# A change to a kernel

A Trainium2 kernel in Tile. Each change is traced through the code before it is run; then its result is given, and at the end why.

## The inputs

From the reference program:

~~~python
D_MODEL = 1024
BATCH = 1
SEQ = 512
DEPTH = 1
N_MEM = 256
RMS_EPS = 1e-6
GN_EPS = 1e-5
ATT_HEADS = 8
ATT_HEAD_DIM = 64
ATT_WIDTH = ATT_HEADS * ATT_HEAD_DIM
ROT_DIM = ATT_HEAD_DIM // 4
ROPE_THETA = 500000.0
DILATED_PATTERNS = ((128, 1), (512, 4), (2048, 16))
RET_HEADS = 4
RET_HEAD_DIM = 128
RET_WIDTH = RET_HEADS * RET_HEAD_DIM
RET_CHUNK = 128
RET_ROPE_THETA = 10000.0
MIX_WIDTH = ATT_WIDTH + RET_WIDTH
IN_PROJ_WIDTH = 3 * ATT_WIDTH + 4 * RET_WIDTH
XATT_HEADS = 4
XATT_HEAD_DIM = D_MODEL // XATT_HEADS
FFN_HIDDEN = -(-(8 * D_MODEL) // (3 * 256)) * 256
kernel_name = "hymba_dilated_retention_hybrid_layer"
_drawn_inputs = setup_inputs
def setup_inputs(seed: int = 0) -> dict:
    key = jax.random.key(seed)
    ks = jax.random.split(key, 20)
    def w(k, shape, fan_in):
        return jax.random.normal(k, shape, jnp.float32) * (fan_in ** -0.5)
    def gain(k, n):
        return 1.0 + 0.05 * jax.random.normal(k, (DEPTH, n), jnp.float32)
    return {
        "x": jax.random.normal(ks[0], (BATCH, SEQ, D_MODEL), jnp.float32),
        "mem": jax.random.normal(ks[1], (BATCH, N_MEM, D_MODEL), jnp.float32),
        "pre_mix_g": gain(ks[2], D_MODEL),
        "post_mix_g": gain(ks[3], D_MODEL),
        "w_in": w(ks[4], (DEPTH, D_MODEL, IN_PROJ_WIDTH), D_MODEL),
        "attn_gn_g": gain(ks[5], ATT_WIDTH),
        "ret_gn_g": gain(ks[6], RET_WIDTH),
        "w_out": w(ks[7], (DEPTH, MIX_WIDTH, D_MODEL), MIX_WIDTH),
        "pre_mem_g": gain(ks[8], D_MODEL),
        "post_mem_g": gain(ks[9], D_MODEL),
        "mem_norm_g": gain(ks[10], D_MODEL),
        "w_q_mem": w(ks[11], (DEPTH, D_MODEL, D_MODEL), D_MODEL),
        "w_kv_mem": w(ks[12], (DEPTH, D_MODEL, 2 * D_MODEL), D_MODEL),
        "w_o_mem": w(ks[13], (DEPTH, D_MODEL, D_MODEL), D_MODEL),
        "pre_ffn_g": gain(ks[14], D_MODEL),
        "post_ffn_g": gain(ks[15], D_MODEL),
        "w_gate_up": w(ks[16], (DEPTH, D_MODEL, 2 * FFN_HIDDEN), D_MODEL),
        "w_down": w(ks[17], (DEPTH, FFN_HIDDEN, D_MODEL), FFN_HIDDEN),
    }
def setup_inputs(seed=0):
    import zlib
    import numpy as np
    out = dict(_drawn_inputs(seed))
    spreads = {}
    factors = {'ret_gn_g': 2.731}
    for name, (base, spread) in spreads.items():
        noise = np.random.default_rng([zlib.crc32(name.encode()), seed]).standard_normal(out[name].shape)
        drawn = base * np.exp(spread * noise) if base else spread * noise
        out[name] = __import__('jax').numpy.asarray(drawn.astype(out[name].dtype))
    for name, factor in factors.items():
        out[name] = (out[name] * factor).astype(out[name].dtype)
    return out
~~~

## The kernel

This version passes the check below. Parts that the changes do not touch are left out, as marked.

~~~python
import math
from contextlib import ExitStack
import numpy as np
import concourse.bass as bass
import concourse.tile as tile
from concourse import mybir
from concourse.masks import make_identity
from concourse._compat import with_exitstack
F32 = mybir.dt.float32
F32R = mybir.dt.float32r
BF16 = mybir.dt.bfloat16
I32 = mybir.dt.int32
AF = mybir.ActivationFunctionType
ALU = mybir.AluOpType
AX = mybir.AxisListType
P = 128
D = 1024
S = 512
NM = 256
KT = D // P
TB = S // P
AH, AD = 8, 64
RH, RD = 4, 128
ROT = 16
XH, XD = 4, 256
FF = 2816
FT = FF // P
EPS = 1e-6
GN_EPS = 1e-5
PATTERNS = ((128, 1), (512, 4), (2048, 16))
NEG = -1.0e30
@with_exitstack
def hybrid_layer(ctx, tc, t, out):
    nc = tc.nc
    cp = ctx.enter_context(tc.tile_pool(name="cp", bufs=1))
    up = ctx.enter_context(tc.tile_pool(name="up", bufs=23))
    wk = ctx.enter_context(tc.tile_pool(name="wk", bufs=4))
    sm = ctx.enter_context(tc.tile_pool(name="sm", bufs=4))
    psp = ctx.enter_context(tc.tile_pool(name="psp", bufs=8, space=bass.MemoryType.PSUM))
    cnt = [0]
    def uname(p):
        cnt[0] += 1
        return f"{p}{cnt[0]}"
    def bank(name):
        return psp.tile([P, 512], F32, tag="ps", name=uname(name))
    def unit(name, dt=F32):
        return up.tile([P, 2048], dt, tag="u", name=uname(name))
    def pair(name):
        return unit(name + "h", F32R), unit(name + "l", F32R)
    def work(name):
        return wk.tile([P, 512], F32, tag="w2k", name=uname(name))
    def row(name):
        return wk.tile([P, D], F32, tag="w4k", name=uname(name), bufs=2)
    def junk():
        return wk.tile([P, D], BF16, tag="junk", name=uname("junk"), bufs=1)
    def small(shape, name):
        big = math.prod(shape[1:]) > 8
        return sm.tile(shape, F32, tag="big" if big else "tiny", name=uname(name), bufs=2 if big else 32)
    def cut(pr, *idx):
        return pr[0][idx], pr[1][idx]
    def part(pr, c0, n):
        return pr[0][:, c0:c0 + n], pr[1][:, c0:c0 + n]
    def mm3(o, sta, mov, start, stop):
        (sh, sl), (mh, ml) = sta, mov
        nc.tensor.matmul(o, lhsT=sh, rhs=mh, start=start, stop=False)
        nc.tensor.matmul(o, lhsT=sh, rhs=ml, start=False, stop=False)
        nc.tensor.matmul(o, lhsT=sl, rhs=mh, start=False, stop=stop)
    def split(src, hi, lo, scale=None):
        if scale is None:
            nc.scalar.copy(hi, src)
            nc.vector.tensor_sub(lo, src, hi.bitcast(F32))
        else:
            nc.scalar.mul(hi, src, scale)
            nc.vector.scalar_tensor_tensor(lo, src, scale, hi.bitcast(F32), op0=ALU.mult, op1=ALU.subtract)
    chunks = [(name, i) for name, idx in (
        ("w_in", range(14)), ("w_kv", range(8)), ("w_out", (2, 3, 0, 1)), ("w_q", range(4)), ("w_o", range(4)),
        ("w_gu", range(FT)), ("w_dn", range(FT // 2))) for i in idx]
    loaded = {}
    def load(pieces=1, swap=False):
        key = chunks.pop(0)
        src = t[key[0]][key[1]]
        raw = unit("raw")
        w = pair("w")
        n = 2048 // pieces
        for i in range(pieces):
            c = slice(i * n, (i + 1) * n)
            nc.sync.dma_start(raw[:, c], src[:, c])
        n = 2048 // max(2, pieces)
        for i in range(max(2, pieces)):
            c = slice(i * n, (i + 1) * n)
            if swap and i == 0:
                nc.vector.tensor_copy(w[0][:, c], raw[:, c])
                nc.vector.tensor_sub(w[1][:, c], raw[:, c], w[0][:, c].bitcast(F32))
            else:
                split(raw[:, c], w[0][:, c], w[1][:, c])
        loaded[key] = w
    def take(name, i, ahead=2):
        while (name, i) not in loaded:
            load()
        while chunks and len(loaded) - 1 < ahead:
            load()
        return loaded.pop((name, i))
    def ahead(name, i):
        while (name, i) in chunks:
            load()
    def rsqrt(v, n, name, e=None):
        e = e or nc.vector
        y = small([P, n], name + "y")
        w = small([P, n], name + "w")
        if n == 1:
            nv = small([P, 1], name + "n")
            e.tensor_scalar(y.bitcast(I32), v.bitcast(I32), -0.5, 1597463007.0, op0=ALU.mult, op1=ALU.add)
            e.tensor_scalar_mul(nv, v, -0.5)
            for _ in range(3):
                e.tensor_scalar(w, y, y, nv, op0=ALU.mult, op1=ALU.mult)
                e.tensor_scalar(y, w, 1.5, y, op0=ALU.add, op1=ALU.mult)
            return y
        nc.vector.tensor_scalar(y.bitcast(I32), v.bitcast(I32), -0.5, 1597463007.0, op0=ALU.mult, op1=ALU.add)
        for _ in range(3):
            nc.vector.tensor_mul(w, y, y)
            nc.vector.scalar_tensor_tensor(w, w, -0.5, v, op0=ALU.mult, op1=ALU.mult)
            nc.vector.scalar_tensor_tensor(y, w, 1.5, y, op0=ALU.add, op1=ALU.mult)
        return y
    def row_rstd(rows, n, width, name, eps=EPS, e=None):
        ss = small([P, n], name + "s")
        for i, r in enumerate(rows):
            nc.scalar.activation(junk()[:, :width], r, AF.Square, accum_out=ss[:, i:i + 1])
        v = small([P, n], name + "v")
        (e or nc.vector).tensor_scalar(v, ss, 1.0 / width, eps, op0=ALU.mult, op1=ALU.add)
        return rsqrt(v, n, name, e)
    def load_rows(name):
        x = [unit("x") for _ in range(2)]
        for i in range(2):
            nc.sync.dma_start(x[i].rearrange("p (b d) -> p b d", b=2),
                              t["x"][i * 256:(i + 1) * 256, :].rearrange("(b p) d -> p b d", p=P))
        return [x[b // 2][:, (b % 2) * D:(b % 2 + 1) * D] for b in range(TB)]
    def load_gain(name):
        g = wk.tile([P, D], F32, tag="g", name=uname("g"), bufs=2)
        src = t[name]
        nc.sync.dma_start(g, bass.AP(tensor=src.tensor, offset=src.offset, ap=[[0, P], [1, D]]))
        return g
    def bcast_row(col, n, dst):
        ps = bank("bc")
        for b in range(n):
            dg = wk.tile([P, P], F32, tag="diag", name=uname("diag"), bufs=1)
            nc.vector.tensor_scalar_mul(dg, ident, col[:, b:b + 1])
            nc.tensor.matmul(ps[:, b * P:(b + 1) * P], lhsT=ones, rhs=dg, start=True, stop=True)
        nc.vector.tensor_copy(dst, ps[:, :n * P])
    gT = cp.tile([P, 3, KT], F32, name="gT")
    nc.scalar.dma_start(gT, t["gT"])
    hT = [pair("hT") for _ in range(2)]
    def hx(k, c0, n):
        return part(hT[k // 4], (k % 4) * S + c0, n)
    def load_xT(k, between=None):
        raw = work("xraw")
        nc.sync.dma_start(raw, t["xT"][:, k, :])
        if between:
            between()
        split(raw, *hx(k, 0, S), gT[:, 0, k:k + 1])
    ident = cp.tile([P, P], F32, name="ident")
    ones = cp.tile([P, P], F32, name="ones")
    nc.gpsimd.memset(ones, 1.0)
    make_identity(nc, ident)
    nc.scalar.mul(junk()[:, :1], ones[:, :1], ones[:, :1])
    load_xT(0, lambda: load(4, True))
    load_xT(1)
    load_xT(2)
    load_xT(3)
    load(2)
    for k in range(4, KT):
        load_xT(k)
    load()
    x = load_rows("x")
    load()
    w_rqk = [take("w_in", i, 0) for i in range(4)]
    rope = unit("rope").rearrange("p (c s) -> p c s", c=4)
    nc.sync.dma_start(rope, t["rope"])
    warm = bank("warm")
    for _ in range(10):
        nc.tensor.matmul(warm[:, :P], lhsT=ones, rhs=ones, start=True, stop=True)
    rqT, rkT = unit("rqT"), unit("rkT")
    pss = [bank("rqk") for _ in range(8)]
    def rqk(f, k):
        w = w_rqk[k // 2]
        mm3(pss[f], part(w, (k % 2) * D + f * P, P), hx(k, 0, S), k == 0, k == KT - 1)
    for k in range(4):
        for f in range(8):
            rqk(f, k)
    ahead("w_in", 4)
    rstd0 = row_rstd(x, TB, D, "r0")
    rbc = None
    for f in range(8):
        for k in range(4, KT):
            rqk(f, k)
        ps = pss[f]
        if rbc is None:
            sc = work("sc")
            nc.scalar.copy(sc, ps)
            ps = sc
            pss[0] = None
            rbc = work("rbc")
            bcast_row(rstd0, TB, rbc)
            for i in range(4):
                nc.gpsimd.tensor_mul(rope[:, i, :], rope[:, i, :], rbc)
        dst = (rqT if f % 2 == 0 else rkT)[:, (f // 2) * S:(f // 2 + 1) * S]
        t1, t2 = work("t1"), work("t2")
        nc.vector.tensor_mul(t1, ps, rope[:, 0, :])
        nc.vector.tensor_mul(t2[0:64], ps[64:128], rope[64:128, 1, :])
        nc.vector.tensor_mul(t2[64:128], ps[0:64], rope[0:64, 1, :])
        nc.gpsimd.tensor_add(dst, t1, t2)
    w_rqk.clear()
    def tok_proj(c0, name, evict):
        ws = []
        def one(b):
            if b == 0:
                ws[:] = [take("w_in", c0, 1), take("w_in", c0 + 1, 2)]
            ps = bank(name)
            for k in range(KT):
                mm3(ps, hx(k, b * P, P), part(ws[k // 4], (k % 4) * 512, 512), k == 0, k == KT - 1)
            if b == TB - 1:
                ws.clear()
            evict(b, ps)
        return [lambda b=b: one(b) for b in range(TB)]
    rv, rg = unit("rv"), unit("rg")
    def evict_rv(b, ps):
        nc.scalar.mul(rv[:, b * 512:(b + 1) * 512], ps, rstd0[:, b:b + 1])
    def evict_rg(b, ps):
        nc.scalar.activation(rg[:, b * 512:(b + 1) * 512], ps, AF.Silu, scale=rstd0[:, b:b + 1])
    for f in tok_proj(4, "rv", evict_rv):
        f()
    rtab = unit("rtab")
    nc.sync.dma_start(rtab[:, :2 * 512], t["rtab"])
    decay, xi = (rtab[:, i * 512:(i + 1) * 512].rearrange("p (h s) -> p h s", h=RH) for i in range(2))
    zeta = cp.tile([P, RH], F32, name="zeta")
    nc.sync.dma_start(zeta, t["zeta"])
    lmask = cp.tile([P, S], F32, name="lmask")
    nc.sync.dma_start(lmask, t["lmask"])
# ... lines 238 to 241 left out
    def yx(k, c0, n):
        return part(yT[k // 4], (k % 4) * S + c0, n)
    def y_transposed(src, k):
        if k // 4 not in yT:
            yT[k // 4] = pair("yT")
        ps = bank("yt")
        for b in range(TB):
            c = b * 512 + (k % 4) * P
            nc.tensor.transpose(ps[:, b * P:(b + 1) * P], src[:, c:c + P], ident)
        split(ps, *yx(k, 0, S), gT[:, 2, k:k + 1])
    inn, key, state = {}, {}, {}
    def ret_inner(h):
        u = unit("ret")
        inn[h] = u
        ps, kt = bank("inn"), bank("kt")
        for c in range(TB):
            s0 = slice(h * S + c * P, h * S + (c + 1) * P)
            nc.tensor.matmul(ps[:, c * P:(c + 1) * P], lhsT=rkT[:, s0], rhs=rqT[:, s0], start=True, stop=True)
        for c in range(TB - 1):
            nc.tensor.transpose(kt[:, c * P:(c + 1) * P], rkT[:, h * S + c * P:h * S + (c + 1) * P], ident)
        nc.vector.tensor_mul(u[:, :512].rearrange("p (c s) -> p c s", c=TB), ps.rearrange("p (c s) -> p c s", c=TB),
                             decay[:, h, None, :].to_broadcast([P, TB, P]))
        nc.scalar.mul(u[:, 512:896], kt[:, :384], zeta[:, h:h + 1])
        nc.gpsimd.tensor_mul(u[:, 896:1280].rearrange("p (c s) -> p c s", c=TB - 1),
                             rqT[:, h * S + P:(h + 1) * S].rearrange("p (c s) -> p c s", c=TB - 1),
                             xi[:, h, None, :].to_broadcast([P, TB - 1, P]))
    def ret_state(h):
        u = inn[h]
        ps = bank("rs")
        for c in range(TB - 1):
            nc.tensor.matmul(ps[:, c * P:(c + 1) * P], lhsT=u[:, 512 + c * P:512 + (c + 1) * P],
                             rhs=rv[:, c * 512 + h * RD:c * 512 + (h + 1) * RD], start=True, stop=True)
        r = u[:, 1280:1664]
        nc.scalar.copy(r[:, :P], ps[:, :P])
        gamma = math.exp(P * math.log(1.0 - 2.0 ** (-5.0 - h)))
        for c in range(1, TB - 1):
            nc.vector.scalar_tensor_tensor(r[:, c * P:(c + 1) * P], r[:, (c - 1) * P:c * P], gamma,
                                           ps[:, c * P:(c + 1) * P], op0=ALU.mult, op1=ALU.add)
# ... lines 280 to 283 left out
        mv = small([P, TB, 2], "rmv")
# ... lines 285 to 307 left out
    def ret_out(h):
        y_transposed(rg, 4 + h)
# ... lines 310 to 313 left out
    def split_q(f, v):
        for i, (h, g) in enumerate(((ha, hb), (hb, ha))):
            o = qk[f][:, i * S:(i + 1) * S]
            nc.scalar.copy(o[h], v[h])
            nc.vector.tensor_sub(o[g], v[h], o[h].bitcast(F32))
    def split_k(f, v):
        for i, (h, g) in enumerate(((ha, hb), (hb, ha))):
            o = qk[f][:, (2 + i) * S:(3 + i) * S]
            l = kl[f // 2][:, (f % 2) * 2 * S + i * S:(f % 2) * 2 * S + (i + 1) * S]
            nc.scalar.copy(o[h], v[h])
            nc.vector.tensor_sub(l[h], v[h], o[h].bitcast(F32))
            nc.scalar.copy(o[g], o[h].bitcast(F32))
            nc.gpsimd.tensor_copy(l[g], l[h].bitcast(F32))
    hr = ROT // 2
    swap = [*range(hr, ROT), *range(hr), *range(ROT, 32)]
    late = []
    def flush():
        while late:
            fn, f, v = late.pop()
            fn(f, v)
    def head_proj(c0, store, name):
        ws = {}
        def one(f):
            if f % 2 == 0:
                ws[0] = take("w_in", c0 + f // 2)
            w = ws[0]
            ps = bank(name)
            for k in range(KT):
                mm3(ps, part(w, k * 256 + (f % 2) * P, P), hx(k, 0, S), k == 0, k == KT - 1)
            t1, t2 = work("t1"), work("t2")
            nc.vector.tensor_mul(t1, ps, rope[:, 2, :])
            nc.vector.stream_shuffle(t2, ps, swap)
            e = nc.vector if f == 3 else nc.gpsimd
            e.tensor_mul(t2, t2, rope[:, 3, :])
            e.tensor_add(t1, t1, t2)
            flush()
            late.append((store, f, t1))
        return [lambda f=f: one(f) for f in range(4)]
    def av_block(b, h0=0, n=AH):
        c = (b % 2) * 1024 + h0 * P
        return av[b // 2][:, c:c + n * P]
    def evict_av(b, ps):
        o = av_block(b).rearrange("p (h t d) -> p h t d", h=AH, t=2)
        v = ps.rearrange("p (h d) -> p h d", h=AH)
        nc.scalar.mul(o[:, :, 0, :], v, rstd0[:, b:b + 1])
        nc.vector.scalar_tensor_tensor(o[:, :, 1, :], v, rstd0[:, b:b + 1], o[:, :, 0, :].bitcast(F32),
                                       op0=ALU.mult, op1=ALU.subtract)
# ... lines 361 to 396 left out
        hi, lo = pair("pT")
# ... lines 398 to 404 left out
        for i, (c0, n) in enumerate(((0, 512), (512, 384), (1024, 384))):
            split(bk[i][:, :n], hi[:, c0:c0 + n], lo[:, c0:c0 + n])
        pTs[h] = hi, lo
    def att_values(h):
        pr, hh = h // 2, h % 2
        rows = slice(hh * 64, hh * 64 + 64)
        ps = bank("oT")
        u = pTs.pop(h)
        for kb, (c0, n, q0) in enumerate(pcol):
            for i in range(2):
                nc.tensor.matmul(ps[:, q0:q0 + n], lhsT=av_block(kb, h, 1), rhs=u[i][:, c0:c0 + n],
                                 start=kb == 0 and i == 0, stop=kb == TB - 1 and i == 1)
        if hh == 0:
            oTb[pr] = work("ot")
        ol = work("ol")
        nc.scalar.copy(ol[ha], ps[hb])
        nc.vector.tensor_add(oTb[pr][rows], ps[ha], ol[ha])
    def att_norm(pr):
        ot = oTb.pop(pr)
        l = lsum.pop(pr)
        ps = bank("otr")
        for b in range(TB):
            nc.tensor.transpose(ps[:, b * P:(b + 1) * P], ot[:, b * P:(b + 1) * P], ident)
        sq = work("sq")
        nc.scalar.activation(sq, ps, AF.Square)
        ss = small([P, TB, 2], "ass")
        nc.vector.tensor_reduce(ss, sq.rearrange("p (b h d) -> p b h d", b=TB, h=2), axis=AX.X, op=ALU.add)
        l2 = small([P, TB, 2], "al2")
        nc.vector.tensor_mul(l2, l, l)
        nc.vector.tensor_scalar_mul(l2, l2, EPS)
        v = small([P, TB * 2], "avv")
        nc.vector.scalar_tensor_tensor(v.rearrange("p (b h) -> p b h", b=TB), ss, 1.0 / AD, l2,
                                       op0=ALU.mult, op1=ALU.add)
        rs = rsqrt(v, TB * 2, "ar").rearrange("p (b h) -> p b h", b=TB)
        y = ya.rearrange("p (b q h d) -> p b q h d", b=TB, q=4, h=2)[:, :, pr]
        nc.vector.tensor_tensor(y,
                                ps.rearrange("p (b h d) -> p b h d", b=TB, h=2),
                                rs[:, :, :, None].to_broadcast([P, TB, 2, AD]), op=ALU.mult)
    def att_out(pr):
        y_transposed(ya, pr)
    mem = {}
    def mem_prepare():
        raw = unit("memTr").rearrange("p (k s) -> p k s", k=KT)
        nc.sync.dma_start(raw, t["memT"])
        m = pair("memT")
        for k in range(KT):
            split(raw[:, k, :], *part(m, k * NM, NM), gT[:, 1, k:k + 1])
        mem["T"] = m
        mem["k"], mem["v"] = pair("kT"), pair("vm")
    def mem_stats():
        mrow = unit("mrow").rearrange("p (b d) -> p b d", b=2)
        nc.sync.dma_start(mrow, t["mem"].rearrange("(b p) d -> p b d", p=P))
        mem["r"] = row_rstd([mrow[:, b, :] for b in range(2)], 2, D, "rm")
        mem["bc"] = cp.tile([P, NM], F32, name="mbc")
        bcast_row(mem["r"], 2, mem["bc"])
    def mem_keys(f):
        if f % 2 == 0:
            mem["w"] = take("w_kv", f // 2, 1)
        ps = bank("mk")
        for k in range(KT):
            mm3(ps[:, :NM], part(mem["w"], k * 256 + (f % 2) * P, P), part(mem["T"], k * NM, NM), k == 0, k == KT - 1)
        kf = work("kf")
        nc.vector.tensor_mul(kf[:, :NM], ps[:, :NM], mem["bc"])
        hi, lo = part(mem["k"], f * NM, NM)
        nc.scalar.copy(hi, kf[:, :NM])
        nc.gpsimd.tensor_sub(lo, kf[:, :NM], hi.bitcast(F32))
    def mem_values(c, b):
        if b == 0:
            mem["w"] = [take("w_kv", 4 + 2 * c + i, i) for i in range(2)]
        ps = bank("mv")
        for k in range(KT):
            mm3(ps, part(mem["T"], k * NM + b * P, P), part(mem["w"][k // 4], (k % 4) * 512, 512), k == 0, k == KT - 1)
        vf = work("vf")
        nc.scalar.mul(vf, ps, mem["r"][:, b:b + 1])
        hi, lo = part(mem["v"], b * D + c * 512, 512)
        nc.scalar.copy(hi, vf)
        nc.gpsimd.tensor_sub(lo, vf, hi.bitcast(F32))
    aq = head_proj(8, split_q, "aq")
    ak = head_proj(10, split_k, "ak")
    ret_inner(0)
# ... lines 485 to 489 left out
    rest = aq + ak
    for step in ((ret_outer, 0), None, (ret_state, 1), (ret_inner, 2), None, (ret_outer, 1), (ret_state, 2), None,
                 (ret_inner, 3), (ret_outer, 2), None, (ret_state, 3), None, (ret_outer, 3)):
        if step:
            step[0](step[1])
# ... lines 495 to 508 left out
    def filler(n=1):
        for _ in range(n):
            if fill:
                fill.pop(0)()
    for i in range(AH):
        if i != 1:
            att_transposes(i)
        if i:
            filler()
        if i % 2 == 0 and i >= 2:
            att_norm(i // 2 - 1)
        if i + 2 < AH:
# ... lines 521 to 524 left out
            filler()
        att_values(i)
    x = load_rows("x")
    g1 = load_gain("post_mix_g")
    ret_out(0)
    att_norm(3)
    ret_out(1)
    filler()
    ret_out(2)
    ret_out(3)
    for p in range(3):
        att_out(p)
    ahead("w_out", 2)
    filler(9)
    att_out(3)
    w_out = {c: take("w_out", c, 0) for c in (2, 3, 0, 1)}
    def residual(pss, b, g, e=None, cuts=((0, 512), (512, 512))):
        e = e or nc.vector
        ss = small([P, len(cuts)], "ps")
        z = row("z")
        v = small([P, 1], "pv")
        for i, (c0, n) in enumerate(cuts):
            c = slice(c0, c0 + n)
            ps = pss[c0 // 512][:, c0 % 512:c0 % 512 + n]
            nc.scalar.activation(junk()[:, :n], ps, AF.Square, accum_out=ss[:, i:i + 1])
            e.tensor_scalar(v, ss[:, i:i + 1], 1.0 / D, v if i else EPS, op0=ALU.mult, op1=ALU.add)
            nc.vector.tensor_mul(z[:, c], ps, g[:, c])
        rs = rsqrt(v, 1, "pr", e)
        for c0, n in cuts:
            c = slice(c0, c0 + n)
            nc.vector.scalar_tensor_tensor(x[b][:, c], z[:, c], rs, x[b][:, c], op0=ALU.mult, op1=ALU.add)
    def normed(b, g, e=None):
        rs = row_rstd([x[b]], 1, D, "nr", e=e)
        h = row("h")
        nc.vector.scalar_tensor_tensor(h, x[b], rs, g, op0=ALU.mult, op1=ALU.mult)
        return h
    def transposed(src, dst, nt, c0):
        for half in range(2):
            ps = bank("tp")
            for j in range(4):
                k = half * 4 + j
                nc.tensor.transpose(ps[:, j * P:(j + 1) * P], src[:, k * P:(k + 1) * P], ident)
            d = [a.rearrange("p (k s) -> p k s", s=nt)[:, half * 4:half * 4 + 4, c0:c0 + P] for a in dst(half)]
            split(ps.rearrange("p (k s) -> p k s", k=4), *d)
    order = (4, 5, 6, 7, 0, 1, 2, 3)
    def out_proj(bs, lhs, ws, ks, name, outer, mid=None):
        pss = {b: [bank(name) for _ in range(2)] for b in bs}
        def one(b, n, i):
            k = ks[i]
            mm3(pss[b][n], lhs(k, b), part(ws[k // 2], (k % 2) * D + n * 512, 512), i == 0, i == KT - 1)
        for c in range(outer):
            for b in bs:
                for n in range(2):
                    for i in (2 * c, 2 * c + 1):
                        one(b, n, i)
        for b in bs:
            for n in range(2):
                if mid and (b, n) == (bs[-1], 1 if len(bs) == 1 else 0):
                    mid()
                for i in range(2 * outer, KT):
                    one(b, n, i)
        return pss
    def y_lhs(k, b):
        return yx(k, b * P, P)
    g2 = load_gain("pre_mem_g")
    HT = 2
    h2 = {}
    def mix_half(hf, mid=None):
        bs = (2 * hf, 2 * hf + 1)
        pss = out_proj(bs, y_lhs, w_out, order, "o1", 2, mid)
        hs = []
        for b in bs:
            e = nc.gpsimd if b == 3 else nc.vector
            residual(pss[b], b, g1, e)
            hs.append(normed(b, g2, e))
        return hs
    def to_half(hs, hf, store):
        p = pair("hh")
        for i, h in enumerate(hs):
            transposed(h, lambda half: p, 256, i * P)
        store[hf] = p
    hs0 = mix_half(0)
    hs1 = mix_half(1, lambda: to_half(hs0, 0, h2))
    w_out.clear()
    wq = [take("w_q", c, 0) for c in range(4)]
    qT, pT, oT = {}, {}, {}
    def query(hf, f):
        if f == 0:
            qT[hf] = pair("qT")
        ps = bank("q")
        for k in range(KT):
            mm3(ps[:, :256], part(wq[f // 2], k * 256 + (f % 2) * P, P), part(h2[hf], k * 256, 256), k == 0, k == KT - 1)
        split(ps[:, :256], *part(qT[hf], f * 256, 256))
    xs = XD ** -0.5
    pms = {}
    def x_scores(b):
        hf, c0 = b // 2, (b % 2) * P
        pm = row("pm")
        l = small([P, XH], "xl")
        mx = small([P, XH], "xm")
        nm = small([P, XH], "xn")
        rl = small([P, XH], "xr")
        kT = mem["k"]
        for hp in range(2):
            ps = bank("xs")
            for h in (2 * hp, 2 * hp + 1):
                for d in range(2):
                    f = 2 * h + d
                    mm3(ps[:, (h % 2) * NM:(h % 2 + 1) * NM], part(qT[hf], f * 256 + c0, P), part(kT, f * NM, NM),
                        d == 0, d == 1)
            c = slice(2 * hp, 2 * hp + 2)
            nc.vector.tensor_reduce(mx[:, c], ps.rearrange("p (h m) -> p h m", h=2), axis=AX.X, op=ALU.max)
            nc.vector.tensor_scalar_mul(nm[:, c], mx[:, c], -xs)
            for h in (2 * hp, 2 * hp + 1):
                nc.scalar.activation(pm[:, h * NM:(h + 1) * NM], ps[:, (h % 2) * NM:(h % 2 + 1) * NM], AF.Exp,
                                     bias=nm[:, h:h + 1], scale=xs, accum_out=l[:, h:h + 1])
            nc.vector.reciprocal(rl[:, c], l[:, c])
            for h in (2 * hp, 2 * hp + 1):
                m = slice(h * NM, (h + 1) * NM)
                nc.vector.tensor_scalar_mul(pm[:, m], pm[:, m], rl[:, h:h + 1])
        pms[b] = pm
    def x_transposes(b):
        hf = b // 2
        if b % 2 == 0:
            pT[hf] = pair("xpT")
        transposed(pms.pop(b), lambda half: pT[hf], 256, (b % 2) * P)
    def x_values(hf):
        oT[hf] = pair("oTx")
        v = mem["v"]
        for f in range(8):
            h = f // 2
            ps = bank("xo")
            for m in range(2):
                mm3(ps[:, :256], part(v, m * D + f * P, P), part(pT[hf], (2 * h + m) * 256, 256), m == 0, m == 1)
            split(ps[:, :256], *part(oT[hf], f * 256, 256))
        del pT[hf]
    def o_lhs(k, b):
        return part(oT[b // 2], k * 256 + (b % 2) * P, P)
    for f in range(8):
        query(0, f)
# ... lines 665 to 671 left out
    query(1, 6)
    query(1, 7)
    h2.clear()
    wo = [take("w_o", c, 0) for c in range(4)]
    g3 = load_gain("post_mem_g")
    x_transposes(0)
    x_scores(2)
    x_transposes(1)
    x_scores(3)
    x_values(0)
    x_transposes(2)
    nat = tuple(range(KT))
    g4 = load_gain("pre_ffn_g")
    h3 = [pair("h3") for _ in range(2)]
    def mem_block(b, mid=None):
        residual(out_proj((b,), o_lhs, wo, nat, "o2", 0, mid)[b], b, g3, nc.gpsimd)
        return normed(b, g4, nc.gpsimd)
    def h3_block(h, b):
        transposed(h, lambda half: [a.rearrange("p (k s) -> p k s", k=4) for a in h3[half]], S, b * P)
    def to_h3(h, b):
        for half in range(2):
            ps = bank("tp")
            for j in range(4):
                k = half * 4 + j
                nc.tensor.transpose(ps[:, j * P:(j + 1) * P], h[:, k * P:(k + 1) * P], ident)
            d = [a.rearrange("p (k s) -> p k s", k=4)[:, :, b * P:(b + 1) * P] for a in h3[half]]
            split(ps.rearrange("p (k s) -> p k s", k=4), *d)
    h = mem_block(0, lambda: x_transposes(3))
    x_values(1)
    ha = mem_block(1)
# ... lines 702 to 706 left out
    def gx(k, c0, n):
        return part(h3[k // 4], (k % 4) * S + c0, n)
    def gate_up(w, pg, pu, c0, n):
        for j, ps in enumerate((pg, pu)):
            for k in range(KT):
                mm3(ps[:, c0:c0 + n], part(w, k * 256 + j * P, P), gx(k, c0, n), k == 0, k == KT - 1)
    def swish(f, pg, pu):
        sg = work("sg")
        nc.scalar.activation(sg, pg, AF.Silu)
        if f % 4 == 0:
            af.append(unit("af"))
        nc.vector.tensor_mul(af[-1][:, (f % 4) * S:(f % 4 + 1) * S], sg, pu)
    first = []
    for f in range(2):
        w, pg, pu = take("w_gu", f), bank("g"), bank("u")
        gate_up(w, pg, pu, 0, 256)
        if f == 0:
            to_h3(hb, 2)
        first.append((w, pg, pu))
    to_h3(hc, 3)
    for f, (w, pg, pu) in enumerate(first):
        gate_up(w, pg, pu, 256, 256)
        swish(f, pg, pu)
    first.clear()
    for f in range(2, FT):
        w, pg, pu = take("w_gu", f), bank("g"), bank("u")
        gate_up(w, pg, pu, 0, S)
        swish(f, pg, pu)
    g5 = load_gain("post_ffn_g")
    aT = {}
    def split_a(i):
        hi, lo = pair("a")
        for j in range(min(4, FT - 4 * i)):
            c = slice(j * S, (j + 1) * S)
            nc.scalar.copy(hi[:, c], af[i][:, c])
            nc.gpsimd.tensor_sub(lo[:, c], af[i][:, c], hi[:, c].bitcast(F32))
        aT[i] = hi, lo
    pss = [[bank("dn") for _ in range(2)] for _ in range(TB)]
    NL = 4
    halves = ((0, 512), (512, 512))
    cuts = [halves] * TB
    def down(b, c0, n, k, w):
        mm3(pss[b][c0 // 512][:, c0 % 512:c0 % 512 + n], part(aT[k // 4], (k % 4) * S + b * P, P),
            part(w, (k % 2) * D + c0, n), k == 0, k == FT - 1)
    for c in range(FT // 2 - NL):
        if c % 2 == 0:
            split_a(c // 2)
        w = take("w_dn", c)
        for b in range(TB):
            for c0, n in cuts[b]:
                for k in (2 * c, 2 * c + 1):
                    down(b, c0, n, k, w)
    for i in range(len(af)):
        if i not in aT:
            split_a(i)
    ws = [take("w_dn", c, 0) for c in range(FT // 2 - NL, FT // 2)]
    for b in range(TB):
        for c0, n in cuts[b]:
            for k in range(FT - 2 * NL, FT):
                down(b, c0, n, k, ws[k // 2 - (FT // 2 - NL)])
        residual(pss[b], b, g5, cuts=cuts[b])
        for i, (c0, n) in enumerate(cuts[b]):
            (nc.sync, nc.scalar)[i % 2].dma_start(out[b * P:(b + 1) * P, c0:c0 + n], x[b][:, c0:c0 + n])
def _constants():
    f = np.float32
    pos = np.arange(S).astype(f)
    def table(dim, theta):
        inv = (f(theta) ** (-(np.arange(0, dim, 2).astype(f) / f(dim)))).astype(f)
        ang = pos[:, None] * inv[None, :]
        return np.cos(ang).astype(f), np.sin(ang).astype(f)
    rope = np.zeros((P, 4, S), f)
    cos, sin = table(RD, 10000.0)
    rope[:64, 0], rope[64:, 0] = cos.T, cos.T
    rope[:64, 1], rope[64:, 1] = sin.T, -sin.T
    cos, sin = table(ROT, 500000.0)
    rope[:, 2] = 1.0
    for r in (0, 64):
        rope[r:r + 8, 2], rope[r + 8:r + 16, 2] = cos.T, cos.T
        rope[r:r + 8, 3], rope[r + 8:r + 16, 3] = -sin.T, sin.T
    log_g = np.log(f(1.0) - f(2.0) ** (f(-5.0) - np.arange(RH, dtype=f))).astype(f)
    n = np.arange(P, dtype=f)
    rel = n[None, None, :] - n[:, None, None]
    decay = np.where(rel >= 0, np.exp(log_g[None, :, None] * np.maximum(rel, 0)), 0) * RD ** -0.5
    xi = np.broadcast_to(np.exp(log_g[:, None] * (n + 1)), (P, RH, P))
    rtab = np.concatenate([decay.reshape(P, -1), xi.reshape(P, -1)], axis=1)
    zeta = np.exp(log_g[None, :] * (P - 1 - n[:, None])) * RD ** -0.5
    d = np.arange(P)[:, None] + (S - P) - np.arange(S)[None, :]
    cnt = sum(((d >= 0) & (d <= w) & (d % r == 0)).astype(np.int64) for w, r in PATTERNS)
    lmask = np.where(cnt > 0, np.log(np.maximum(cnt, 1)) / AD ** -0.5, NEG)
    return {"rope": rope, "rtab": np.ascontiguousarray(rtab, f), "zeta": np.ascontiguousarray(zeta, f), "lmask": np.ascontiguousarray(lmask, f)}
def _layout(inp):
    a = {k: np.asarray(v) for k, v in inp.items()}
    def cols(w, c0):
        return w[:, c0:c0 + 256].reshape(KT, P, 256).transpose(1, 0, 2).reshape(P, 2048)
    def tiles(w, ca, cb):
        return np.concatenate([w[:, ca:ca + P].reshape(KT, P, P), w[:, cb:cb + P].reshape(KT, P, P)], axis=2) \
            .transpose(1, 0, 2).reshape(P, 2048)
    def wide(w, c0, half):
        return w[half * 512:(half + 1) * 512, c0:c0 + 512].reshape(4, P, 512).transpose(1, 0, 2).reshape(P, 2048)
    def rows(w):
        n = w.shape[0] // 256
        return w.reshape(n, 2, P, w.shape[1]).transpose(0, 2, 1, 3).reshape(n, P, 2048)
    wi = a["w_in"][0]
    rqk = np.concatenate([wi[:, c0 + h * P:c0 + (h + 1) * P] for h in range(RH) for c0 in (1536, 2048)], axis=1)
    w_in = list(rows(rqk))
    for c0 in (2560, 3072):
        w_in += [wide(wi, c0, 0), wide(wi, c0, 1)]
    for c0 in (0, 512):
# ... lines 815 to 817 left out
    w_kv = [cols(kv, 256 * c) for c in range(4)]
    for c0 in (1024, 1536):
# ... lines 820 to 823 left out
    mem = a["mem"][0]
    gT = np.stack([a["pre_mix_g"][0], a["mem_norm_g"][0],
                   np.concatenate([a["attn_gn_g"][0], a["ret_gn_g"][0]])])
    return {
# ... lines 828 to 833 left out
        "post_mix_g": a["post_mix_g"], "pre_mem_g": a["pre_mem_g"], "post_mem_g": a["post_mem_g"],
        "pre_ffn_g": a["pre_ffn_g"], "post_ffn_g": a["post_ffn_g"],
    }
def kernel(**inputs):
    import concourse.bacc as _bacc
    import concourse.tile as _tile
    from concourse.bass_utils import run_bass_kernel_spmd as _run
    nc = _bacc.Bacc("TRN2", target_bir_lowering=False, num_devices=1, dynamic_dma_scratch_size=1024)
    arrays, aps = {}, {}
    for name, v in {**_layout(inputs), **_constants()}.items():
        v = np.ascontiguousarray(v)
        arrays[f"in_{name}"] = v
        aps[name] = nc.dram_tensor(f"in_{name}", v.shape, mybir.dt.from_np(v.dtype), kind="ExternalInput").ap()
    out = nc.dram_tensor("out_0", (S, D), F32, kind="ExternalOutput").ap()
    with _tile.TileContext(nc) as tc:
        hybrid_layer(tc, aps, out)
    r = _run(nc, [arrays], core_ids=[0])
    return r.results[0]["out_0"].reshape(1, S, D)
~~~

## The check

Each version is built for the chip and then run in the instruction-level simulator with its race detector on. The run must end, and the outputs must be finite and agree with the reference within bounds. A version can fail by a data race, a semaphore race, a deadlock, NaN or inf, wrong values, a read of memory that it has not written, or a refusal by the build. The simulator fills memory that was never written with NaN and refuses most reads of bytes that still belong to an earlier tile. Tile gives a tile its slot at its first write; tiles of one tag take their slots in the order in which the code first writes them, while other ready work may be reordered; a deadlock over slots is found when the kernel is built.

## Change 1, to the kernel above

~~~diff
--- before.py
+++ after.py
@@ -34,6 +34,7 @@
     nc = tc.nc
     cp = ctx.enter_context(tc.tile_pool(name="cp", bufs=1))
     up = ctx.enter_context(tc.tile_pool(name="up", bufs=23))
+    rawp = ctx.enter_context(tc.tile_pool(name="rawp", bufs=2))
     wk = ctx.enter_context(tc.tile_pool(name="wk", bufs=4))
     sm = ctx.enter_context(tc.tile_pool(name="sm", bufs=4))
     psp = ctx.enter_context(tc.tile_pool(name="psp", bufs=8, space=bass.MemoryType.PSUM))
@@ -50,7 +51,7 @@
     def work(name):
         return wk.tile([P, 512], F32, tag="w2k", name=uname(name))
     def row(name):
-        return wk.tile([P, D], F32, tag="w4k", name=uname(name), bufs=2)
+        return unit(name)[:, :D]
     def junk():
         return wk.tile([P, D], BF16, tag="junk", name=uname("junk"), bufs=1)
     def small(shape, name):
@@ -75,34 +76,47 @@
     chunks = [(name, i) for name, idx in (
         ("w_in", range(14)), ("w_kv", range(8)), ("w_out", (2, 3, 0, 1)), ("w_q", range(4)), ("w_o", range(4)),
         ("w_gu", range(FT)), ("w_dn", range(FT // 2))) for i in idx]
-    loaded = {}
-    def load(pieces=1, swap=False):
+    fetched, ready, taken = [], {}, set()
+    LOW = {"w_kv": "p", "w_out": "p"}
+    def fetch(pieces=1):
+        if not chunks:
+            return
         key = chunks.pop(0)
         src = t[key[0]][key[1]]
-        raw = unit("raw")
-        w = pair("w")
+        raw = rawp.tile([P, 2048], F32, tag="raw", name=uname("raw"))
         n = 2048 // pieces
         for i in range(pieces):
-            c = slice(i * n, (i + 1) * n)
-            nc.sync.dma_start(raw[:, c], src[:, c])
-        n = 2048 // max(2, pieces)
-        for i in range(max(2, pieces)):
-            c = slice(i * n, (i + 1) * n)
-            if swap and i == 0:
-                nc.vector.tensor_copy(w[0][:, c], raw[:, c])
-                nc.vector.tensor_sub(w[1][:, c], raw[:, c], w[0][:, c].bitcast(F32))
-            else:
-                split(raw[:, c], w[0][:, c], w[1][:, c])
-        loaded[key] = w
-    def take(name, i, ahead=2):
-        while (name, i) not in loaded:
-            load()
-        while chunks and len(loaded) - 1 < ahead:
-            load()
-        return loaded.pop((name, i))
-    def ahead(name, i):
-        while (name, i) in chunks:
-            load()
+            nc.sync.dma_start(raw[:, i * n:(i + 1) * n], src[:, i * n:(i + 1) * n])
+        fetched.append([key, raw, None, 0])
+    def piece(n=1024, first=False):
+        if not fetched:
+            return False
+        e = fetched[0]
+        if e[2] is None:
+            e[2] = pair("w")
+        key, raw, w, c0 = e
+        c = slice(c0, c0 + n)
+        if first:
+            nc.vector.tensor_copy(w[0][:, c], raw[:, c])
+        else:
+            nc.scalar.copy(w[0][:, c], raw[:, c])
+        low = nc.gpsimd if LOW.get(key[0]) == "p" else nc.vector
+        low.tensor_sub(w[1][:, c], raw[:, c], w[0][:, c].bitcast(F32))
+        e[3] += n
+        ready[key] = w
+        if e[3] == 2048:
+            fetched.pop(0)
+            fetch()
+        return True
+    def bg(n=1, ahead=2):
+        for _ in range(n):
+            if fetched and (len(ready) - (fetched[0][0] in ready) < ahead):
+                piece()
+    def take(name, i):
+        key = (name, i)
+        while key not in ready or (fetched and fetched[0][0] == key):
+            assert piece()
+        return ready.pop(key)
     def rsqrt(v, n, name, e=None):
         e = e or nc.vector
         y = small([P, n], name + "y")
@@ -134,11 +148,14 @@
             nc.sync.dma_start(x[i].rearrange("p (b d) -> p b d", b=2),
                               t["x"][i * 256:(i + 1) * 256, :].rearrange("(b p) d -> p b d", p=P))
         return [x[b // 2][:, (b % 2) * D:(b % 2 + 1) * D] for b in range(TB)]
-    def load_gain(name):
-        g = wk.tile([P, D], F32, tag="g", name=uname("g"), bufs=2)
-        src = t[name]
-        nc.sync.dma_start(g, bass.AP(tensor=src.tensor, offset=src.offset, ap=[[0, P], [1, D]]))
-        return g
+    def load_gains(*names):
+        u = unit("g")
+        out = []
+        for i, name in enumerate(names):
+            src = t[name]
+            out.append(u[:, i * D:(i + 1) * D])
+            nc.sync.dma_start(out[-1], bass.AP(tensor=src.tensor, offset=src.offset, ap=[[0, P], [1, D]]))
+        return out
     def bcast_row(col, n, dst):
         ps = bank("bc")
         for b in range(n):
@@ -151,47 +168,62 @@
     hT = [pair("hT") for _ in range(2)]
     def hx(k, c0, n):
         return part(hT[k // 4], (k % 4) * S + c0, n)
-    def load_xT(k, between=None):
-        raw = work("xraw")
-        nc.sync.dma_start(raw, t["xT"][:, k, :])
-        if between:
-            between()
-        split(raw, *hx(k, 0, S), gT[:, 0, k:k + 1])
+    xraw = {}
+    def fetch_xT(k):
+        xraw[k] = work("xraw")
+        nc.sync.dma_start(xraw[k], t["xT"][:, k, :])
+    def split_xT(k):
+        split(xraw.pop(k), *hx(k, 0, S), gT[:, 0, k:k + 1])
     ident = cp.tile([P, P], F32, name="ident")
     ones = cp.tile([P, P], F32, name="ones")
     nc.gpsimd.memset(ones, 1.0)
     make_identity(nc, ident)
     nc.scalar.mul(junk()[:, :1], ones[:, :1], ones[:, :1])
-    load_xT(0, lambda: load(4, True))
-    load_xT(1)
-    load_xT(2)
-    load_xT(3)
-    load(2)
-    for k in range(4, KT):
-        load_xT(k)
-    load()
-    x = load_rows("x")
-    load()
-    w_rqk = [take("w_in", i, 0) for i in range(4)]
+    fetch_xT(0)
+    fetch(4)
+    for k in (1, 2, 3):
+        fetch_xT(k)
+    split_xT(0)
+    fetch(2)
+    fetch_xT(4)
+    piece(512, True)
+    piece(512)
+    split_xT(1)
+    piece(512)
+    piece(512)
+    split_xT(2)
+    split_xT(3)
     rope = unit("rope").rearrange("p (c s) -> p c s", c=4)
-    nc.sync.dma_start(rope, t["rope"])
     warm = bank("warm")
     for _ in range(10):
         nc.tensor.matmul(warm[:, :P], lhsT=ones, rhs=ones, start=True, stop=True)
     rqT, rkT = unit("rqT"), unit("rkT")
     pss = [bank("rqk") for _ in range(8)]
+    w_rqk = {}
     def rqk(f, k):
-        w = w_rqk[k // 2]
-        mm3(pss[f], part(w, (k % 2) * D + f * P, P), hx(k, 0, S), k == 0, k == KT - 1)
+        mm3(pss[f], part(w_rqk[k // 2], (k % 2) * D + f * P, P), hx(k, 0, S), k == 0, k == KT - 1)
     for k in range(4):
+        if k % 2 == 0:
+            w_rqk[k // 2] = take("w_in", k // 2)
         for f in range(8):
             rqk(f, k)
-    ahead("w_in", 4)
+            if f in (1, 6):
+                bg(1)
+            elif f == 3:
+                split_xT(k + 4)
+                if k + 5 < KT:
+                    fetch_xT(k + 5)
+        if k == 1:
+            x = load_rows("x")
+            nc.sync.dma_start(rope, t["rope"])
+    w_rqk[2], w_rqk[3] = take("w_in", 2), take("w_in", 3)
     rstd0 = row_rstd(x, TB, D, "r0")
     rbc = None
     for f in range(8):
         for k in range(4, KT):
             rqk(f, k)
+        if f % 2 == 1:
+            bg(1)
         ps = pss[f]
         if rbc is None:
             sc = work("sc")
@@ -204,21 +236,23 @@
                 nc.gpsimd.tensor_mul(rope[:, i, :], rope[:, i, :], rbc)
         dst = (rqT if f % 2 == 0 else rkT)[:, (f // 2) * S:(f // 2 + 1) * S]
         t1, t2 = work("t1"), work("t2")
+        nc.scalar.copy(t2[0:64], ps[64:128])
+        nc.scalar.copy(t2[64:128], ps[0:64])
         nc.vector.tensor_mul(t1, ps, rope[:, 0, :])
-        nc.vector.tensor_mul(t2[0:64], ps[64:128], rope[64:128, 1, :])
-        nc.vector.tensor_mul(t2[64:128], ps[0:64], rope[0:64, 1, :])
+        nc.vector.tensor_mul(t2, t2, rope[:, 1, :])
         nc.gpsimd.tensor_add(dst, t1, t2)
     w_rqk.clear()
     def tok_proj(c0, name, evict):
         ws = []
         def one(b):
             if b == 0:
-                ws[:] = [take("w_in", c0, 1), take("w_in", c0 + 1, 2)]
+                ws[:] = [take("w_in", c0), take("w_in", c0 + 1)]
             ps = bank(name)
             for k in range(KT):
                 mm3(ps, hx(k, b * P, P), part(ws[k // 4], (k % 4) * 512, 512), k == 0, k == KT - 1)
             if b == TB - 1:
                 ws.clear()
+            bg(1)
             evict(b, ps)
         return [lambda b=b: one(b) for b in range(TB)]
     rv, rg = unit("rv"), unit("rg")
@@ -340,6 +374,7 @@
             ps = bank(name)
             for k in range(KT):
                 mm3(ps, part(w, k * 256 + (f % 2) * P, P), hx(k, 0, S), k == 0, k == KT - 1)
+            bg(1)
             t1, t2 = work("t1"), work("t2")
             nc.vector.tensor_mul(t1, ps, rope[:, 2, :])
             nc.vector.stream_shuffle(t2, ps, swap)
@@ -444,7 +479,7 @@
         y_transposed(ya, pr)
     mem = {}
     def mem_prepare():
-        raw = unit("memTr").rearrange("p (k s) -> p k s", k=KT)
+        raw = rawp.tile([P, KT, NM], F32, tag="raw", name=uname("memTr"))
         nc.sync.dma_start(raw, t["memT"])
         m = pair("memT")
         for k in range(KT):
@@ -452,33 +487,39 @@
         mem["T"] = m
         mem["k"], mem["v"] = pair("kT"), pair("vm")
     def mem_stats():
-        mrow = unit("mrow").rearrange("p (b d) -> p b d", b=2)
+        mrow = rawp.tile([P, 2, D], F32, tag="raw", name=uname("mrow"))
         nc.sync.dma_start(mrow, t["mem"].rearrange("(b p) d -> p b d", p=P))
         mem["r"] = row_rstd([mrow[:, b, :] for b in range(2)], 2, D, "rm")
         mem["bc"] = cp.tile([P, NM], F32, name="mbc")
         bcast_row(mem["r"], 2, mem["bc"])
     def mem_keys(f):
         if f % 2 == 0:
-            mem["w"] = take("w_kv", f // 2, 1)
+            mem["w"] = take("w_kv", f // 2)
         ps = bank("mk")
         for k in range(KT):
             mm3(ps[:, :NM], part(mem["w"], k * 256 + (f % 2) * P, P), part(mem["T"], k * NM, NM), k == 0, k == KT - 1)
+        bg(1)
         kf = work("kf")
         nc.vector.tensor_mul(kf[:, :NM], ps[:, :NM], mem["bc"])
         hi, lo = part(mem["k"], f * NM, NM)
         nc.scalar.copy(hi, kf[:, :NM])
         nc.gpsimd.tensor_sub(lo, kf[:, :NM], hi.bitcast(F32))
-    def mem_values(c, b):
-        if b == 0:
-            mem["w"] = [take("w_kv", 4 + 2 * c + i, i) for i in range(2)]
-        ps = bank("mv")
-        for k in range(KT):
-            mm3(ps, part(mem["T"], k * NM + b * P, P), part(mem["w"][k // 4], (k % 4) * 512, 512), k == 0, k == KT - 1)
-        vf = work("vf")
-        nc.scalar.mul(vf, ps, mem["r"][:, b:b + 1])
-        hi, lo = part(mem["v"], b * D + c * 512, 512)
-        nc.scalar.copy(hi, vf)
-        nc.gpsimd.tensor_sub(lo, vf, hi.bitcast(F32))
+    mvb = {}
+    def mem_values(c, half):
+        w = take("w_kv", 4 + 2 * c + half)
+        for b in range(2):
+            if half == 0:
+                mvb[b] = bank("mv")
+            for k in range(4):
+                kk = half * 4 + k
+                mm3(mvb[b], part(mem["T"], kk * NM + b * P, P), part(w, k * 512, 512), kk == 0, kk == KT - 1)
+            bg(1)
+            if half:
+                vf = work("vf")
+                nc.scalar.mul(vf, mvb[b], mem["r"][:, b:b + 1])
+                hi, lo = part(mem["v"], b * D + c * 512, 512)
+                nc.scalar.copy(hi, vf)
+                nc.gpsimd.tensor_sub(lo, vf, hi.bitcast(F32))
     aq = head_proj(8, split_q, "aq")
     ak = head_proj(10, split_k, "ak")
     ret_inner(0)
@@ -525,7 +566,7 @@
             filler()
         att_values(i)
     x = load_rows("x")
-    g1 = load_gain("post_mix_g")
+    g1, g2 = load_gains("post_mix_g", "pre_mem_g")
     ret_out(0)
     att_norm(3)
     ret_out(1)
@@ -534,10 +575,9 @@
     ret_out(3)
     for p in range(3):
         att_out(p)
-    ahead("w_out", 2)
     filler(9)
     att_out(3)
-    w_out = {c: take("w_out", c, 0) for c in (2, 3, 0, 1)}
+    w_out = {c: take("w_out", c) for c in (2, 3, 0, 1)}
     def residual(pss, b, g, e=None, cuts=((0, 512), (512, 512))):
         e = e or nc.vector
         ss = small([P, len(cuts)], "ps")
@@ -583,10 +623,10 @@
                     mid()
                 for i in range(2 * outer, KT):
                     one(b, n, i)
+                bg(1, 4)
         return pss
     def y_lhs(k, b):
         return yx(k, b * P, P)
-    g2 = load_gain("pre_mem_g")
     HT = 2
     h2 = {}
     def mix_half(hf, mid=None):
@@ -606,7 +646,7 @@
     hs0 = mix_half(0)
     hs1 = mix_half(1, lambda: to_half(hs0, 0, h2))
     w_out.clear()
-    wq = [take("w_q", c, 0) for c in range(4)]
+    wq = [take("w_q", c) for c in range(4)]
     qT, pT, oT = {}, {}, {}
     def query(hf, f):
         if f == 0:
@@ -614,6 +654,8 @@
         ps = bank("q")
         for k in range(KT):
             mm3(ps[:, :256], part(wq[f // 2], k * 256 + (f % 2) * P, P), part(h2[hf], k * 256, 256), k == 0, k == KT - 1)
+        if hf and f > 1:
+            bg(1, 4)
         split(ps[:, :256], *part(qT[hf], f * 256, 256))
     xs = XD ** -0.5
     pms = {}
@@ -672,8 +714,8 @@
     query(1, 6)
     query(1, 7)
     h2.clear()
-    wo = [take("w_o", c, 0) for c in range(4)]
-    g3 = load_gain("post_mem_g")
+    wo = [take("w_o", c) for c in range(4)]
+    g3, g4 = load_gains("post_mem_g", "pre_ffn_g")
     x_transposes(0)
     x_scores(2)
     x_transposes(1)
@@ -681,7 +723,6 @@
     x_values(0)
     x_transposes(2)
     nat = tuple(range(KT))
-    g4 = load_gain("pre_ffn_g")
     h3 = [pair("h3") for _ in range(2)]
     def mem_block(b, mid=None):
         residual(out_proj((b,), o_lhs, wo, nat, "o2", 0, mid)[b], b, g3, nc.gpsimd)
@@ -710,6 +751,7 @@
         for j, ps in enumerate((pg, pu)):
             for k in range(KT):
                 mm3(ps[:, c0:c0 + n], part(w, k * 256 + j * P, P), gx(k, c0, n), k == 0, k == KT - 1)
+            bg(1)
     def swish(f, pg, pu):
         sg = work("sg")
         nc.scalar.activation(sg, pg, AF.Silu)
@@ -732,7 +774,7 @@
         w, pg, pu = take("w_gu", f), bank("g"), bank("u")
         gate_up(w, pg, pu, 0, S)
         swish(f, pg, pu)
-    g5 = load_gain("post_ffn_g")
+    g5, = load_gains("post_ffn_g")
     aT = {}
     def split_a(i):
         hi, lo = pair("a")
@@ -756,10 +798,12 @@
             for c0, n in cuts[b]:
                 for k in (2 * c, 2 * c + 1):
                     down(b, c0, n, k, w)
+            if b % 2:
+                bg(1, NL)
     for i in range(len(af)):
         if i not in aT:
             split_a(i)
-    ws = [take("w_dn", c, 0) for c in range(FT // 2 - NL, FT // 2)]
+    ws = [take("w_dn", c) for c in range(FT // 2 - NL, FT // 2)]
     for b in range(TB):
         for c0, n in cuts[b]:
             for k in range(FT - 2 * NL, FT):
@@ -777,7 +821,7 @@
     rope = np.zeros((P, 4, S), f)
     cos, sin = table(RD, 10000.0)
     rope[:64, 0], rope[64:, 0] = cos.T, cos.T
-    rope[:64, 1], rope[64:, 1] = sin.T, -sin.T
+    rope[:64, 1], rope[64:, 1] = -sin.T, sin.T
     cos, sin = table(ROT, 500000.0)
     rope[:, 2] = 1.0
     for r in (0, 64):
@@ -845,7 +889,7 @@
         arrays[f"in_{name}"] = v
         aps[name] = nc.dram_tensor(f"in_{name}", v.shape, mybir.dt.from_np(v.dtype), kind="ExternalInput").ap()
     out = nc.dram_tensor("out_0", (S, D), F32, kind="ExternalOutput").ap()
-    with _tile.TileContext(nc) as tc:
+    with _tile.TileContext(nc, linearize=True) as tc:
         hybrid_layer(tc, aps, out)
     r = _run(nc, [arrays], core_ids=[0])
     return r.results[0]["out_0"].reshape(1, S, D)
~~~

### Trace

1. The hunks, in order.
   - A pool `rawp`, `bufs=2`, is added.
   - `row` becomes a slice of a tag `u` unit, so tag `w4k` goes.
   - `load`/`ahead` are replaced by `fetch`, `piece`, `bg`, and a new `take`. Raw weights move from tag `u` to tag `raw`.
   - `load_gain` becomes `load_gains` on a unit, so tag `g` goes.
   - xT loading is cut into `fetch_xT` and `split_xT` (tag `w2k`, 4 slots).
   - The start-up sequence and the rqk loop are reordered.
   - The retention rotation uses two scalar copies and one full multiply.
   - The rqk loops, `tok_proj`, `head_proj`, `mem_keys`, `mem_values`, `out_proj`, `query`, `gate_up` and the down loop gain `bg`.
   - `mem_prepare` and `mem_stats` take their row buffers from tag `raw`.
   - `mem_values` accumulates over two calls in banks kept in `mvb`.
   - Gains are loaded in pairs: `g1, g2`, then `g3, g4`, then `g5`.
   - The sign of the sine table is swapped.
   - `TileContext` gets `linearize=True`.

2. Space. Per partition, before: `up` 23 × 8192 = 188416, `w2k` 8192, `w4k` 8192, `g` 8192, `junk` 2048, `diag` 512, giving 215552 bytes. After: `up` 188416, `rawp` 2 × 8192 = 16384, `w2k` 8192, `junk` 2048, `diag` 512, which is also 215552. The pools `cp` and `sm` are unchanged. The sums are equal, so the build meets no new shortage.

3. Rotation sign. The old code gave `t2[0:64]` = `ps[64:128]` × `rope[64:128, 1]`, and that table half was `-sin`. The new copy puts `ps[64:128]` in `t2[0:64]` and multiplies by `rope[0:64, 1]`, now `-sin.T`. The upper half becomes `ps[0:64]` × `+sin`, as before. The copies read PSUM (or `sc`, for f = 0) and write fp32 SBUF on ScalarE, which the Trainium skill's PSUM page allows. Both halves of `t2` are written before the multiply. The values agree.

4. xT. Is every raw written and split before use? `fetch_xT(0)`, 1, 2, 3 fill four `w2k` slots. `split_xT(0)` precedes `fetch_xT(4)`, so the fifth tile finds a slot. In the loop at k = 0, f = 3, `split_xT(4)` runs and then `fetch_xT(5)`; at k = 3, `split_xT(7)` runs with no further fetch. The second loop reads k = 4..7 only after that. All eight are written before their reads.

5. The weight queue at start-up. `fetch(4)` appends w_in 0 and `fetch(2)` appends w_in 1, so `fetched` has two entries and both `raw` slots are in use. Four `piece` calls of 512 take `e[3]` to 2048, and then `fetched.pop(0)` and `fetch()` run: the list is [w_in 1, w_in 2]. The new raw replaces w_in 0's, whose splits are already written in the code. `take("w_in", 0)` finds the key in `ready`, and `fetched[0][0]` is w_in 1, so it returns at once. The ordinary chain works.

6. The length of `fetched` in a middle trip. `piece` pops only at 2048 and calls `fetch()` in the same breath; `fetch` returns without appending only when `chunks` is empty. There are 14 + 8 + 4 + 4 + 4 + 22 + 11 = 67 chunks. So from start-up until the 67th chunk is fetched, the list holds exactly two entries. Each has a `raw` tile that has been written by DMA and still has at least one `piece` to be read by. Both slots of `rawp` are occupied at every point between calls.

7. Who else uses tag `raw`? `mem_prepare` has `raw = rawp.tile([P, KT, NM], F32, tag="raw", ...)` followed by `nc.sync.dma_start(raw, t["memT"])`. The shape is 8 × 256 × 4 = 8192 bytes, so the size fits, but it is a third tile for two slots. `mem_stats` does the same with `mrow`. Does something free a slot first? `mem_prepare` contains no `piece`, `bg` or `take`; its lines go from the tile to the DMA to eight `split` calls.

8. Could the queue be empty or short when `mem_prepare` runs? The call's place is among left-out lines and is not guessed. It must precede `mem_keys`, which reads `mem["T"]` and takes w_kv 0, chunk number 15 of 67. The w_kv chunks are followed by 45 more, so by step 6 two entries are outstanding at any such place. The best case is that the head entry is half split; its second half is still a later `piece`.

9. The wait in that state. The DMA of memT needs the slot of the head entry, or of the entry behind it. Either slot becomes free only after all readers of that raw, including a `piece` written after `mem_prepare`. That `piece` comes after the eight splits of memT on ScalarE and VectorE, and those need the DMA. With `linearize=True`, read by its name as keeping the written order, the later `piece` cannot run ahead of the waiting DMA and splits. So DMA waits for release, release waits for `piece`, and `piece` waits behind the DMA.

10. Would reordering rescue it if `linearize` did less? If the head entry has no pair yet, its `pair("w")` is first written in tag `u` after `memT`'s pair, because tiles of one tag are first written in code order; memT's pair cannot be written until its raw arrives, so the cycle stands. The second entry behind it never has a pair at this point, so it does not help. Only a half-split head could be finished early, and only with free reordering. What precisely `linearize` does is not printed, so this is a small remaining opening. `mrow` would meet the same condition afterwards.

11. The remaining places.
    - `mem_values` keeps two banks across calls, each with one accumulation chain: `kk == 0` starts and `kk == KT - 1` stops, on a bank of its own. The Trainium skill says another group's first matmul clears bits over its own bank and quadrants, so other banks do not disturb it. The fill list is left out; the old arguments (c, b) take the same values 0 and 1 as (c, half).
    - w_out order (2, 3, 0, 1) matches `chunks`.
    - `low` on GpSimd for w_kv and w_out touches SBUF only, which is legal.
    - `g2` moves earlier and is still written by its own DMA before `normed` reads it.
    - Tag `u` now also carries rows and gains. Its total at every point cannot be formed with lines left out.

12. Weighing. Arithmetic, operands and space show no fault. The third tile in a two-slot tag is met wherever `mem_prepare` stands, since both slots are always held by weights whose splits come later. It stops the run before any value can be compared. The forecast is a slot deadlock found at the build, at the memT load.

Verdict before the run: it deadlocks (chance of passing: 14 in 100).

### Result

The version deadlocked.

~~~text
DeadlockException: Deadlock detected!
Tile mrow118_789 (needed by I-790, InstDMACopy from kernel.py::491) is waiting for a slot of tag 'raw' of pool 'rawp' (bufs=2); all of that tag's slots are held by raw117_786, raw96_684.
If the tiles on a line above must be live at the same time, raise bufs= for their tag or give some of them another tag.
  line 892, in kernel: with _tile.TileContext(nc, linearize=True) as tc:
~~~

## Trying a fix

Steps 7 to 10 found this: `mrow118_789` is the third tile, `raw117_786` and `raw96_684` the two held for later `piece` calls. Both memory buffers need tag `u` again; `bg` in `out_proj` must likewise leave `u` slots for rows, and it is lowered in the `mem` functions too, which is a guess.

~~~diff
--- before.py
+++ after.py
@@ -480,5 +480,5 @@
     mem = {}
     def mem_prepare():
-        raw = rawp.tile([P, KT, NM], F32, tag="raw", name=uname("memTr"))
+        raw = unit("memTr").rearrange("p (k s) -> p k s", k=KT)
         nc.sync.dma_start(raw, t["memT"])
         m = pair("memT")
@@ -488,5 +488,5 @@
         mem["k"], mem["v"] = pair("kT"), pair("vm")
     def mem_stats():
-        mrow = rawp.tile([P, 2, D], F32, tag="raw", name=uname("mrow"))
+        mrow = unit("mrow").rearrange("p (b d) -> p b d", b=2)
         nc.sync.dma_start(mrow, t["mem"].rearrange("(b p) d -> p b d", p=P))
         mem["r"] = row_rstd([mrow[:, b, :] for b in range(2)], 2, D, "rm")
@@ -499,5 +499,5 @@
         for k in range(KT):
             mm3(ps[:, :NM], part(mem["w"], k * 256 + (f % 2) * P, P), part(mem["T"], k * NM, NM), k == 0, k == KT - 1)
-        bg(1)
+        bg(1, 1)
         kf = work("kf")
         nc.vector.tensor_mul(kf[:, :NM], ps[:, :NM], mem["bc"])
@@ -514,5 +514,5 @@
                 kk = half * 4 + k
                 mm3(mvb[b], part(mem["T"], kk * NM + b * P, P), part(w, k * 512, 512), kk == 0, kk == KT - 1)
-            bg(1)
+            bg(1, 1)
             if half:
                 vf = work("vf")
@@ -624,5 +624,6 @@
                 for i in range(2 * outer, KT):
                     one(b, n, i)
-                bg(1, 4)
+                if len(bs) == 1:
+                    bg(1, 2)
         return pss
     def y_lhs(k, b):
@@ -633,4 +634,5 @@
         bs = (2 * hf, 2 * hf + 1)
         pss = out_proj(bs, y_lhs, w_out, order, "o1", 2, mid)
+        bg(4 * hf, 4)
         hs = []
         for b in bs:
~~~

Tag `raw` now serves the weight queue alone. In `mix_half`, `x` 2, gains 1, `yT` 4, `w_out` 8 and memory keys and values 4 make 19 units; two prefetched `w_q` pairs would make 23 and leave `z` none. Without them, two rows and the `hh` pair reach exactly 23. Two `w_gu` pairs likewise just fit the memory blocks. The new risk is tag `u` in the left-out attention lines, where the count cannot be closed; passing is somewhat likelier than not. Chance of passing: 60 in 100.

The patched version passed the check.

The run confirms that the two memory buffers can leave tag `raw`; the patched version was not run on a chip. It cures the fault. The four `bg` hunks give up some prefetch; those in `mem_keys` and `mem_values` guess at left-out lines. "need tag `u` again" is too strong: any slot outside the weight queue would do. The `w_gu` count also rests on left-out lines.

## Why change 1 failed

The deciding rule is that a slot frees only after its tile's last access, here the last read by a `piece`; the code and the message support it. `piece` does `fetched.pop(0)` and `fetch()` together, so the queue refills each slot as it frees one. Unless a `piece` written later runs ahead, no other tile of that tag finds room until `chunks` is empty. Before the change `load()` wrote every split at once, so no raw tile stayed outstanding, and both memory buffers were units.

On a chip. The build stops while the instructions are being ordered, so no program exists and nothing reaches a chip.

The trace in hindsight. Steps 6 and 7 decided it. Step 12 is false in "at the memT load": the message names mrow118_789, from `mem_stats`. Step 10's "`mrow` would meet the same condition afterwards" is false in its order: mrow is the tile that stopped the build. Step 10's argument from the order of tag `u` does not carry over to mrow, since `mem_stats` in the failing version writes no tile of that tag. The order of the two calls rested on left-out lines. The doubt in steps 8 and 10 about a half-split head is settled for this case: names 117 and 118 are consecutive, so raw96 had no pair yet. Step 9 read `linearize=True` by its name; the message confirms the deadlock but not how far the flag alone matters. The patched version keeps the flag and passed. The sum of 215552 bytes and the 67 chunks recount correctly.

To carry over. When a prefetch queue keeps every slot of a tag occupied until pieces written later, check each other tile put on that tag: the release that its first write waits for must not need work that is held behind that write. Where the written order is kept, every piece written later is such work; where it is not, look for what holds the piece back.
